# Dense gate construction in `routing_and_gates`: a third of the gated one-hot octets moved from ScalarE to GpSimd

A Trainium2 kernel in raw Bass, reviewed for correctness before it was run.

## The reference

~~~python
import math
import jax, jax.numpy as jnp
from jax import lax
import numpy as np
D_MODEL = 1024
BATCH = 1
SEQ = 256
DEPTH = 1
DEC_BATCH = 1
DEC_SEQ = 512
PAST_LEN = 128
GRID_W = 64
N_HEADS = 16
N_KV_HEADS = 4
HEAD_DIM = 64
ATTN_Q_WIDTH = N_HEADS * HEAD_DIM
ATTN_KV_WIDTH = N_KV_HEADS * HEAD_DIM
ROPE_THETA = 10000.0
Q_BLOCK = 128
SG_WIDTH = 1024
SG_GROUPS = 8
SG_GROUP_DIM = SG_WIDTH // SG_GROUPS
SG_CHUNK = 128
N_BRANCHES = 2
IN_SPLITS = (ATTN_Q_WIDTH,
             ATTN_Q_WIDTH + ATTN_KV_WIDTH,
             ATTN_Q_WIDTH + 2 * ATTN_KV_WIDTH,
             ATTN_Q_WIDTH + 2 * ATTN_KV_WIDTH + 2 * SG_WIDTH)
IN_WIDTH = ATTN_Q_WIDTH + 2 * ATTN_KV_WIDTH + 2 * SG_WIDTH + N_BRANCHES * D_MODEL
N_MEM = 256
XA_HEADS = 4
XA_HEAD_DIM = D_MODEL // XA_HEADS
PEER_HEADS = 8
PEER_N_KEYS = 128
PEER_N_EXPERTS = PEER_N_KEYS * PEER_N_KEYS
PEER_D_KEY = 256
PEER_HALF = PEER_D_KEY // 2
PEER_TOPK = 16
PEER_TOKEN_BLOCK = 128
EPS = 1e-6
kernel_name = 'hybrid_gqa_sgu_peer_encoder'
def rmsnorm(x, g):
    x32 = x.astype(jnp.float32)
    y = x32 * lax.rsqrt(jnp.mean(x32 * x32, axis=-1, keepdims=True) + EPS)
    return (y * g.astype(jnp.float32)).astype(x.dtype)
def axial_rope_tables(n_tokens):
    rows = n_tokens // GRID_W
    row_pos = jnp.repeat(jnp.arange(rows, dtype=jnp.float32), GRID_W)
    col_pos = jnp.tile(jnp.arange(GRID_W, dtype=jnp.float32), rows)
    n_freq = HEAD_DIM // 4
    inv_freq = ROPE_THETA ** (-jnp.arange(n_freq, dtype=jnp.float32) / n_freq)
    ang_r = row_pos[:, None] * inv_freq[None, :]
    ang_c = col_pos[:, None] * inv_freq[None, :]
    return jnp.cos(ang_r), jnp.sin(ang_r), jnp.cos(ang_c), jnp.sin(ang_c)
def _rotate(x, cos, sin):
    x1, x2 = jnp.split(x, 2, axis=-1)
    c = cos[None, :, None, :]
    s = sin[None, :, None, :]
    return jnp.concatenate([x1 * c - x2 * s, x2 * c + x1 * s], axis=-1)
def apply_axial_rope(x, cos_r, sin_r, cos_c, sin_c):
    x32 = x.astype(jnp.float32)
    xr, xc = jnp.split(x32, 2, axis=-1)
    out = jnp.concatenate([_rotate(xr, cos_r, sin_r), _rotate(xc, cos_c, sin_c)], axis=-1)
    return out.astype(x.dtype)
def block_attention(q, k, v):
    B, S = q.shape[0], q.shape[1]
    n_blk = S // Q_BLOCK
    grp = N_HEADS // N_KV_HEADS
    scale = 1.0 / math.sqrt(HEAD_DIM)
    qb = q.reshape(B, n_blk, Q_BLOCK, N_KV_HEADS, grp, HEAD_DIM).transpose(1, 0, 3, 4, 2, 5)
    def one_block(q_blk):
        s = jnp.einsum('bkgqd,bskd->bkgqs', q_blk, k).astype(jnp.float32) * scale
        p = jax.nn.softmax(s, axis=-1).astype(v.dtype)
        return jnp.einsum('bkgqs,bskd->bkgqd', p, v)
    o = lax.map(one_block, qb)
    return o.transpose(1, 0, 4, 2, 3, 5).reshape(B, S, ATTN_Q_WIDTH)
def spatial_gating(z, norm_g, w_s, b_s):
    B, S = z.shape[0], z.shape[1]
    u, v = jnp.split(z, 2, axis=-1)
    v = rmsnorm(v, norm_g)
    vc = v.reshape(B, S // SG_CHUNK, SG_CHUNK, SG_GROUPS, SG_GROUP_DIM)
    sv = jnp.einsum('gpq,bnqgc->bnpgc', w_s, vc) + b_s.T[:, :, None]
    return u * sv.reshape(B, S, SG_WIDTH)
def cross_attention(h, mem_n, wq, wkv, wo):
    B, S = h.shape[0], h.shape[1]
    M = mem_n.shape[1]
    q = (h @ wq).reshape(B, S, XA_HEADS, XA_HEAD_DIM)
    k, v = jnp.split(mem_n @ wkv, 2, axis=-1)
    k = k.reshape(B, M, XA_HEADS, XA_HEAD_DIM)
    v = v.reshape(B, M, XA_HEADS, XA_HEAD_DIM)
    s = jnp.einsum('bshd,bmhd->bhsm', q, k).astype(jnp.float32) * (1.0 / math.sqrt(XA_HEAD_DIM))
    p = jax.nn.softmax(s, axis=-1).astype(v.dtype)
    o = jnp.einsum('bhsm,bmhd->bshd', p, v).reshape(B, S, D_MODEL)
    return o @ wo
def peer_ffn(h, w_q, sub_k1, sub_k2, e_down, e_up):
    B, S, D = h.shape
    n_tok = B * S
    hb = h.reshape(n_tok // PEER_TOKEN_BLOCK, PEER_TOKEN_BLOCK, D)
    def one_block(xb):
        n = xb.shape[0]
        q = (xb @ w_q).reshape(n, PEER_HEADS, PEER_D_KEY)
        q1, q2 = jnp.split(q, 2, axis=-1)
        s1 = jnp.einsum('nhd,hkd->nhk', q1, sub_k1).astype(jnp.float32)
        s2 = jnp.einsum('nhd,hkd->nhk', q2, sub_k2).astype(jnp.float32)
        v1, i1 = lax.top_k(s1, PEER_TOPK)
        v2, i2 = lax.top_k(s2, PEER_TOPK)
        cand = (v1[..., :, None] + v2[..., None, :]).reshape(n, PEER_HEADS, PEER_TOPK * PEER_TOPK)
        top_s, top_c = lax.top_k(cand, PEER_TOPK)
        e1 = jnp.take_along_axis(i1, top_c // PEER_TOPK, axis=-1)
        e2 = jnp.take_along_axis(i2, top_c % PEER_TOPK, axis=-1)
        idx = e1 * PEER_N_KEYS + e2
        g = jax.nn.softmax(top_s, axis=-1).astype(xb.dtype)
        act = jax.nn.gelu(jnp.einsum('nhkd,nd->nhk', e_down[idx], xb))
        return jnp.einsum('nhk,nhkd->nd', g * act, e_up[idx])
    return lax.map(one_block, hb).reshape(B, S, D)
def encoder_layer(x, mem, norm_mix_g, w_in, q_norm_g, k_norm_g, sg_norm_g, sg_w, sg_b,
                  w_attn_o, w_sg_o, w_out, norm_xa_g, norm_mem_g, wq_xa, wkv_xa, wo_xa,
                  norm_ffn_g, w_peer_q, peer_k1, peer_k2, expert_down, expert_up):
    B, S = x.shape[0], x.shape[1]
    h = rmsnorm(x, norm_mix_g)
    proj = h @ w_in
    q, k, v, z_sg, gate_logits = jnp.split(proj, IN_SPLITS, axis=-1)
    q = rmsnorm(q.reshape(B, S, N_HEADS, HEAD_DIM), q_norm_g)
    k = rmsnorm(k.reshape(B, S, N_KV_HEADS, HEAD_DIM), k_norm_g)
    v = v.reshape(B, S, N_KV_HEADS, HEAD_DIM)
    cos_r, sin_r, cos_c, sin_c = axial_rope_tables(S)
    q = apply_axial_rope(q, cos_r, sin_r, cos_c, sin_c)
    k = apply_axial_rope(k, cos_r, sin_r, cos_c, sin_c)
    attn_branch = block_attention(q, k, v) @ w_attn_o
    sg_branch = spatial_gating(jax.nn.gelu(z_sg), sg_norm_g, sg_w, sg_b) @ w_sg_o
    g_attn, g_sg = jnp.split(jax.nn.sigmoid(gate_logits), N_BRANCHES, axis=-1)
    x = x + (g_attn * attn_branch + g_sg * sg_branch) @ w_out
    x = x + cross_attention(rmsnorm(x, norm_xa_g), rmsnorm(mem, norm_mem_g), wq_xa, wkv_xa, wo_xa)
    x = x + peer_ffn(rmsnorm(x, norm_ffn_g), w_peer_q, peer_k1, peer_k2, expert_down, expert_up)
    return x
def setup_inputs(seed: int = 0) -> dict:
    key = jax.random.key(seed)
    ks = jax.random.split(key, 32)
    f32 = jnp.float32
    def nrm(k, shape, scale):
        return jax.random.normal(k, shape, dtype=f32) * scale
    def gain(k, shape):
        return 1.0 + 0.02 * jax.random.normal(k, shape, dtype=f32)
    return {
        'x_prompt': nrm(ks[0], (BATCH, SEQ, D_MODEL), 1.0),
        'x_sample': nrm(ks[1], (DEC_BATCH, DEC_SEQ, D_MODEL), 1.0),
        'mem_prompt': nrm(ks[2], (BATCH, N_MEM, D_MODEL), 1.0),
        'mem_sample': nrm(ks[3], (DEC_BATCH, N_MEM, D_MODEL), 1.0),
        'norm_mix_g': gain(ks[4], (DEPTH, D_MODEL)),
        'w_in': nrm(ks[5], (DEPTH, D_MODEL, IN_WIDTH), D_MODEL ** -0.5),
        'q_norm_g': gain(ks[6], (DEPTH, HEAD_DIM)),
        'k_norm_g': gain(ks[7], (DEPTH, HEAD_DIM)),
        'sg_norm_g': gain(ks[8], (DEPTH, SG_WIDTH)),
        'sg_w': nrm(ks[9], (DEPTH, SG_GROUPS, SG_CHUNK, SG_CHUNK), 0.5 * SG_CHUNK ** -0.5),
        'sg_b': 1.0 + nrm(ks[10], (DEPTH, SG_GROUPS, SG_CHUNK), 0.1),
        'w_attn_o': nrm(ks[11], (DEPTH, ATTN_Q_WIDTH, D_MODEL), ATTN_Q_WIDTH ** -0.5),
        'w_sg_o': nrm(ks[12], (DEPTH, SG_WIDTH, D_MODEL), SG_WIDTH ** -0.5),
        'w_out': nrm(ks[13], (DEPTH, D_MODEL, D_MODEL), D_MODEL ** -0.5),
        'norm_xa_g': gain(ks[14], (DEPTH, D_MODEL)),
        'norm_mem_g': gain(ks[15], (DEPTH, D_MODEL)),
        'wq_xa': nrm(ks[16], (DEPTH, D_MODEL, D_MODEL), D_MODEL ** -0.5),
        'wkv_xa': nrm(ks[17], (DEPTH, D_MODEL, 2 * D_MODEL), D_MODEL ** -0.5),
        'wo_xa': nrm(ks[18], (DEPTH, D_MODEL, D_MODEL), D_MODEL ** -0.5),
        'norm_ffn_g': gain(ks[19], (DEPTH, D_MODEL)),
        'w_peer_q': nrm(ks[20], (DEPTH, D_MODEL, PEER_HEADS * PEER_D_KEY), D_MODEL ** -0.5),
        'peer_k1': nrm(ks[21], (DEPTH, PEER_HEADS, PEER_N_KEYS, PEER_HALF), PEER_HALF ** -0.5),
        'peer_k2': nrm(ks[22], (DEPTH, PEER_HEADS, PEER_N_KEYS, PEER_HALF), PEER_HALF ** -0.5),
        'expert_down': nrm(ks[23], (DEPTH, PEER_N_EXPERTS, D_MODEL), D_MODEL ** -0.5),
        'expert_up': nrm(ks[24], (DEPTH, PEER_N_EXPERTS, D_MODEL), 0.5),
        'final_norm_g': gain(ks[25], (D_MODEL,)),
    }
def reference(x_prompt, x_sample, mem_prompt, mem_sample, norm_mix_g, w_in, q_norm_g, k_norm_g,
              sg_norm_g, sg_w, sg_b, w_attn_o, w_sg_o, w_out, norm_xa_g, norm_mem_g, wq_xa, wkv_xa,
              wo_xa, norm_ffn_g, w_peer_q, peer_k1, peer_k2, expert_down, expert_up, final_norm_g):
    xp = x_prompt
    xs = x_sample
    for l in range(DEPTH):
        params = (norm_mix_g[l], w_in[l], q_norm_g[l], k_norm_g[l], sg_norm_g[l], sg_w[l], sg_b[l],
                  w_attn_o[l], w_sg_o[l], w_out[l], norm_xa_g[l], norm_mem_g[l], wq_xa[l], wkv_xa[l],
                  wo_xa[l], norm_ffn_g[l], w_peer_q[l], peer_k1[l], peer_k2[l], expert_down[l],
                  expert_up[l])
        xp = encoder_layer(xp, mem_prompt, *params)
        xs = encoder_layer(xs, mem_sample, *params)
    y_prompt = rmsnorm(xp, final_norm_g)
    y_sample = rmsnorm(xs, final_norm_g)
    return (y_prompt, y_sample)
_drawn_inputs = setup_inputs
def setup_inputs(seed=0):
    import zlib
    import numpy as np
    out = dict(_drawn_inputs(seed))
    spreads = {}
    factors = {'q_norm_g': 5.885,
     'k_norm_g': 6.486,
     'sg_norm_g': 3.93,
     'norm_xa_g': 5.134,
     'norm_mem_g': 4.058,
     'final_norm_g': 7.861,
     'norm_ffn_g': 5.814}
    for name, (base, spread) in spreads.items():
        noise = np.random.default_rng([zlib.crc32(name.encode()), seed]).standard_normal(out[name].shape)
        drawn = base * np.exp(spread * noise) if base else spread * noise
        out[name] = __import__('jax').numpy.asarray(drawn.astype(out[name].dtype))
    for name, factor in factors.items():
        out[name] = (out[name] * factor).astype(out[name].dtype)
    return out
~~~

## The kernel before

This version passed the check below.

Parts that the change does not touch are left out, as marked.

~~~python
from contextlib import ExitStack
import numpy as np
import concourse.bass as bass
from concourse import mybir
F32 = mybir.dt.float32
F32R = mybir.dt.float32r
I32 = mybir.dt.int32
BF16 = mybir.dt.bfloat16
U32 = mybir.dt.uint32
ALU = mybir.AluOpType
ACT = mybir.ActivationFunctionType
AX_X = mybir.AxisListType.X
P = 128
D = 1024
KB = D // P
CH = 512
HK = KB // 2
SAMPLE, PROMPT = 512, 256
NT = (SAMPLE + PROMPT) // P
TOK = NT * P
NH, NKV, HD = 16, 4, 64
MEM = 256
XH, XD = 4, 256
NM = MEM // P
G_SG = 8
PH, NK, TOPK = 8, 128, 16
NE = PH * TOPK
EPS = 1e-6
LOWEST = -3.4e38
ND = 3
NG = NT - ND
DENSE = ND * P
BW = 4
BB = 2 * BW
NBODY = NK // BB
WT = 32
NPR = PROMPT // P * NE
RAW = 4
W_KV, W_Q, W_U, W_VS, W_GA, W_GS = 0, 1, 3, 5, 7, 9
W_AO, W_SO, W_OUT, W_XKV, W_XQ, W_XO, W_PQ, W_END = 11, 13, 15, 17, 21, 23, 25, 29
# ... lines 41 to 49 left out
PAIRED = [(cb // 2, (cb % 2) * 2 * P, cb % 2 == 0, cb, slice(0, 2 * P), 2 * (cb // 2) + 2) for cb in range(4)]
class Pool:
# ... lines 52 to 79 left out
    def sb(self, name, shape, dt=F32):
        return self.ctx.enter_context(self.nc.sbuf_tensor(Pool.unique(name), shape, dt))
    def sem(self, name):
        handle = self.nc.alloc_semaphore(name=Pool.unique(name))
        Pool.stage.append(handle)
        return handle
    def kept(self, name):
        return Pool.semaphores.enter_context(self.nc.semaphore(name))
class Rows:
    K = 6
# ... lines 90 to 112 left out
class Stream:
    KEPT = (*range(2, 12), *range(46, 58))
    def __init__(self, nc, ctx, wall):
# ... lines 116 to 120 left out
        self.rests = nc.dram_tensor("weight_rests", (len(self.KEPT), P, HK, CH), F32).ap()
# ... lines 122 to 133 left out
    def rest(self, sp, h):
        if self.is_loaded(h):
            sp.wait_ge(self.hi_done, h + 1)
            sp.wait_ge(self.lo_stored[h % 2], 16 * self.of_slot(2 * W_END - 1 - (h + 1) % 2, self.is_stored))
            sp.dma_start(self.lo[:, h % 2].bitcast(F32), self.rests[self.KEPT.index(h - 2 * W_END)]).then_inc(self.lo_loaded[h % 2], 16)
            return
        sp.wait_ge(self.lo_done, self.made(h))
        if self.is_stored(h):
            sp.dma_start(self.rests[self.KEPT.index(h)], self.lo[:, h % 2].bitcast(F32)).then_inc(self.lo_stored[h % 2], 16)
    def load(self, sp, first, end):
        for h in range(first, end):
# ... lines 145 to 318 left out
class Choice:
    HERE = 3
    WIDE = 4
    SPLIT = WIDE * TOPK
    NC = SPLIT + (TOPK - WIDE) * WIDE
    LOOK = 2 * 2 * TOPK
# ... lines 325 to 354 left out
    def link(self, dve, last):
        last.then_inc(self.chain, 1)
        self.links += 1
        dve.wait_ge(self.chain, self.links)
    def rank(self, dve, r, aside=lambda: None):
        NT, pos, shifted, part_b, start = self.NT, self.pos, self.shifted, self.part_b, self.start
# ... lines 361 to 393 left out
        if r >= 1:
# ... lines 395 to 406 left out
            if u == 0:
                dve.wait_ge(self.place_done, 1)
            if u >= 2:
                dve.wait_ge(self.looked_up, u - 1)
            dve.tensor_tensor(self.pick[:, u % 2], part_b[:].rearrange("p h s j -> p (h s j)").unsqueeze(1).broadcast_to(
                (P, TOPK, self.LOOK)), self.place[:], ALU.is_equal).then_inc(self.marked, 1)
            dve.wait_ge(self.marked, u + 1)
    def shift(self, dve):
        g = self.GATE.rearrange("p t (h j) -> p (t h) j", j=TOPK)
        self.link(dve, dve.tensor_copy(self.gsum[:], g[:, :, 0]))
        dve.tensor_tensor(g, g, self.gsum[:].unsqueeze(2).broadcast_to((P, self.NT * PH, TOPK)), ALU.subtract).then_inc(
            self.g_shift, 1)
    def soften(self, act):
        act.wait_ge(self.g_shift, 1)
        act.activation(self.GATE, self.GATE, ACT.Exp).then_inc(self.g_exp, 1)
    def finish(self, dve):
# ... lines 423 to 430 left out
        self.link(dve, dve.reciprocal(self.gsum[:], self.gsum[:]))
        dve.tensor_tensor(g, g, self.gsum[:].unsqueeze(2).broadcast_to((P, self.NT * PH, TOPK)), ALU.mult).then_inc(
            self.listed, 1)
    def look_up(self, pool, r):
# ... lines 435 to 463 left out
def mixer_inputs(nc, block, st, q, bg, x_in, T, Y, qT, kT, v_sb, lin, tr, A, U, GA, GS, stage, ident, gains, choice=None, norm=None, routed=None):
    NT, H = q.nt, q.h0
    Y = Y[:, q.t0:q.t0 + NT, :]
    Pool.next_stage()
    with ExitStack() as ctx:
# ... lines 469 to 479 left out
        STG = 3
        SOFTEN = 5
# ... lines 482 to 486 left out
        NQ = 3 * NT
        NALL = 11 * NT
        spills = [n for n in range(NQ, NALL) if not 5 * NT <= n < 7 * NT]
        SETS = 4 // NT
# ... lines 491 to 516 left out
        def _(pe):
# ... lines 518 to 522 left out
            def qk_turn(n):
                pe.wait_ge(roped, n + 1)
                if n >= 2:
                    pe.wait_ge(copied, n - 1)
                for b in range(4):
                    last = pe.transpose(tr[:, n % 2, b * P:(b + 1) * P], rope[:, n % 2, b * P:(b + 1) * P], ident[:])
# ... lines 529 to 534 left out
        def _(act):
# ... lines 536 to 545 left out
            def copy(n):
# ... lines 547 to 549 left out
                dst = (kT[:, :, t * P:(t + 1) * P] if c == 0 else
                       qT[:, 4 * (c - 1):4 * c, t * P:(t + 1) * P])
                act.activation(dst, src, ACT.Copy).then_inc(copied, 1)
            for c in range(11):
                if 1 <= c <= 3:
# ... lines 555 to 585 left out
        def _(dve):
# ... lines 587 to 591 left out
            if q.first:
                st.split_lo(dve, 1)
            dve.wait_ge(small_in, 64)
            dve.tensor_scalar(qg[:], qg[:], HD ** -0.5, None, ALU.mult).then_inc(table_done, 1)
            dve.wait_ge(table_done, 1)
# ... lines 597 to 680 left out
        def _(pool):
# ... lines 682 to 686 left out
            for dst, src in ((cos[:], A["cos"]),
                             (sin[:], A["sin"]), (qg[:], A["qg"].broadcast_to((P, HD))),
                             (kg[:], A["kg"].broadcast_to((P, HD)))):
                pool.dma_start(dst, src).then_inc(small_in, 16)
            if not q.first:
                for r in range(choice.HERE, choice.units + 1):
# ... lines 693 to 695 left out
        def projected(eng):
            eng.wait_ge(copied, NQ)
            eng.wait_ge(o.freed, NALL)
        def spills_done(eng):
# ... lines 700 to 702 left out
def attention(nc, block, tag, bg, T, ident, lin, tr, units, heads, outs, width_of, scores_of, crossed):
    with ExitStack() as ctx:
        m = Pool(nc, ctx)
        KMAX = max(width_of(u) for u in units)
# ... lines 707 to 712 left out
        N = len(units)
# ... lines 714 to 718 left out
        def _(pe):
# ... lines 720 to 727 left out
            def turn(u):
                pe.wait_ge(normed, u + 1)
                if u >= 3:
                    pe.wait_ge(copied, u - 2)
                for kb in range(width_of(units[u]) // P):
                    last = pe.transpose(lin[:, 3 + u % 3, kb * P:(kb + 1) * P],
                                        probs[:, u % 3, kb * P:(kb + 1) * P], ident[:])
                last.then_inc(turned, 1)
            def values(u):
                pe.wait_ge(copied, u + 1)
                h, t = head_of[units[u][:2]], units[u][2]
                for p in (p for p in outs if p["head"] == h):
# ... lines 740 to 756 left out
        def _(act):
# ... lines 758 to 764 left out
            def copy(u):
# ... lines 766 to 769 left out
                act.activation(pT[:, u % 3, 0:kbs, :],
                               lin[:, 3 + u % 3, 0:kbs * P].rearrange("p (k q) -> p k q", k=kbs),
                               ACT.Copy).then_inc(copied, 1)
            for step in range(N + 4):
                for n, p in enumerate(banks):
# ... lines 775 to 814 left out
def self_attention(nc, block, q, bg, T, qT, kT, v_sb, ident, lin, tr, projected):
    with ExitStack() as ctx:
# ... lines 817 to 829 left out
        def _(pe):
# ... lines 831 to 843 left out
            def turn(p):
                for e in range(2):
                    pe.wait_ge(normed, 2 * p + e + 1)
                    if p >= 1:
                        pe.wait_ge(copied, 2 * p - 1 + e)
                    for kb in range(q.nt):
                        last = pe.transpose(lin[:, 4 + e, kb * P:(kb + 1) * P],
                                            probs[:, p % 3, e, kb * P:(kb + 1) * P], ident[:])
                    last.then_inc(turned, 1)
            def values(p):
                n, t = pairs[p]
                kv = kv_of(n)
                pe.wait_ge(copied, 2 * p + 2)
                if t == 0 and n >= 2:
                    pe.wait_ge(out_lo, n - 1)
# ... lines 859 to 876 left out
        def _(act):
# ... lines 878 to 885 left out
            def copy(p):
# ... lines 887 to 889 left out
                for e in range(2):
                    act.wait_ge(turned, 2 * p + e + 1)
                    act.activation(pT[:, p % 2, e, 0:kbs, :],
                                   lin[:, 4 + e, 0:kbs * P].rearrange("p (k q) -> p k q", k=kbs),
                                   ACT.Copy).then_inc(copied, 1)
            for step in range(N + 4):
                for n in range(NH // 2):
# ... lines 897 to 934 left out
def mixer_outputs(nc, block, st, q, bg, x_in, T, Y, G, lin, tr, A, U, GA, GS, ident, cleared, attended, spills_done):
    NT, H = q.nt, q.h0 + 2 * W_AO
    X, Y = Y, Y[:, q.t0:q.t0 + NT, :]
    with ExitStack() as ctx:
        m = Pool(nc, ctx)
        norm = Norm(nc, ctx, "sg", Y, NT)
        M = G[:, 0:NM, :]
# ... lines 942 to 945 left out
        RING = NT
# ... lines 947 to 957 left out
        NO = 2 * NT
# ... lines 959 to 989 left out
        def _(pe):
# ... lines 991 to 993 left out
            norm.wait(pe)
            pe.wait_ge(small_in, 48)
            pe.wait_ge(o.freed, NO)
            for g in range(G_SG):
# ... lines 998 to 1031 left out
        def _(dve):
            def each(j, oo, use):
                for c in range(2):
# ... lines 1035 to 1046 left out
                    if j == 0 and c == 0:
                        dve.wait_ge(small_in, 48)
                        norm.dve(dve, Y, sgn[:])
            def gated(oo, n, t, cols, s):
                dve.tensor_tensor(G[:, t, cols], lin[:, t, :], s, ALU.mult).then_inc(oo.freed, 1)
            def added(oo, n, t, cols, s):
# ... lines 1053 to 1072 left out
        def _(pool):
# ... lines 1074 to 1078 left out
            for dst, src in ((sgn[:], A["sg_gain"].broadcast_to((P, D))), (sgw[:], A["sgw"]), (sgb[:], A["sgb"])):
                pool.dma_start(dst, src).then_inc(small_in, 16)
            bg.pool(pool)
        def mixed(eng):
            eng.wait_ge(o3.freed, NO)
        return norm_m, mixed
def cross_inputs(nc, block, st, q, bg, x_in, T, Y, G, keysT, vals, lin, tr, A, ident, gains, norm_m, mixed, cleared):
    NT, H = q.nt, q.h0 + 2 * W_XKV
    X, Y = Y, Y[:, q.t0:q.t0 + NT, :]
    with ExitStack() as ctx:
        m = Pool(nc, ctx)
        M = G[:, 0:NM, :]
# ... lines 1091 to 1117 left out
        def _(act):
# ... lines 1119 to 1125 left out
            for c in range(2):
                st.split_hi(act, H + 2 * c + 2)
                square_next(2 * c + 2)
                for bank, col, _, cb, cols, need in PAIRED:
                    act.wait_ge(o_k.ready, 4 * c + need)
                    act.activation(keysT[:, 4 * c + cb, :], lin[:, bank, col:col + MEM], ACT.Copy).then_inc(o_k.freed, 1)
                st.split_hi(act, H + 2 * c + 3)
                square_next(2 * c + 3)
# ... lines 1134 to 1170 left out
def cross_attention(nc, block, q, bg, T, G, keysT, vals, ident, lin, tr, crossed):
# ... lines 1172 to 1174 left out
    NB = XD // P
# ... lines 1176 to 1183 left out
def routing(nc, block, st, q, bg, T, Y, G, H, E12, GATE, IDX, lin, tr, A, ident, gains, attended):
    NT, H0 = q.nt, q.h0 + 2 * W_XO
    tiles = slice(q.t0, q.t0 + NT)
    Y = Y[:, tiles, :]
    with ExitStack() as ctx:
# ... lines 1189 to 1199 left out
        NPC = 4
# ... lines 1201 to 1204 left out
        def _(pe):
# ... lines 1206 to 1212 left out
            turn.pe(pe, normed)
            pe.wait_ge(small_in, 48)
            def scores(c, t):
                i = c * NT + t
# ... lines 1217 to 1219 left out
                for j in range(4):
                    last = pe.matmul(tr[:, i % 2, j * NK:(j + 1) * NK], qT[:, j, t * P:(t + 1) * P],
                                     subk[:, 4 * c + j, :], start=True, stop=True)
                last.then_inc(s_ready, 1)
# ... lines 1224 to 1230 left out
        def _(act):
# ... lines 1232 to 1244 left out
            for c in range(NPC):
# ... lines 1246 to 1249 left out
                st.split_hi(act, H0 + 6 + 2 * c)
                for bank, col, _, cb, cols, need in q.features:
                    act.wait_ge(o_q.ready, 4 * c + need)
                    if c >= 1:
                        act.wait_ge(s_ready, NT * c)
                    act.activation(qT[:, cb, cols], lin[:, bank, col:col + q.n],
                                   ACT.Copy).then_inc(o_q.freed, 1)
                st.split_hi(act, H0 + 7 + 2 * c)
            copy(NPC - 1)
        @block.vector
        def _(dve):
# ... lines 1261 to 1273 left out
            st.split_lo(dve, H0 + 5)
            dve.wait_ge(small_in, 48)
            for r in range(NT):
                last = dve.tensor_tensor(H[:, r, :], G[:, r, :], row[:], ALU.mult)
# ... lines 1278 to 1285 left out
        def _(pool):
            attended(pool)
            for dst, src in ((row[:], A["ffn_row"].broadcast_to((P, D))),
                             (subk[:], A["subk"]), (iota[:], A["iota"])):
                pool.dma_start(dst, src).then_inc(small_in, 16)
            pool.wait_ge(small_in, 48)
            pool.tensor_copy(choice.place[:], iota[:].unsqueeze(2).broadcast_to((P, TOPK, choice.LOOK))).then_inc(
                choice.place_done, 1)
            for r in range(choice.HERE):
                choice.look_up(pool, r)
# ... lines 1296 to 1300 left out
def routing_and_gates(nc, block, st, q, bg, T, Y, G, H, E12, GATE, IDX, WD, lin, tr, A, ident, gains, attended):
# ... lines 1302 to 1304 left out
    with ExitStack() as ctx:
        m = Pool(nc, ctx)
        peer = m.sb("peer", [P, NK * WT])
        qT = peer[:, :4 * 4 * P].rearrange("p (b n) -> p b n", b=4)
        norm = Norm(nc, ctx, "ffn", Y, NT, peer[:, 0:D])
        pairs = m.sb("pairs", [P, ND, 3, P])
        row = pairs[:].rearrange("p t j n -> p (t j n)")[:, 0:D]
        turn = Turn(nc, ctx, "ffnt", G, T, lin, ident, gains[:, 3, :], NT)
        subk = peer[:, 4 * 4 * P:].rearrange("p (j k) -> p j k", k=NK)
        iota = m.sb("iota", [P, TOPK])
        LOOK = 2 * 2 * TOPK
        place = m.sb("place", [P, TOPK, LOOK], BF16)
        begun = bg.done
        score_rows = [G[:].rearrange("p t (u j k) -> p (t u) j k", u=2, j=4),
                      bg.ring[:].rearrange("p t (u j k) -> p (t u) j k", u=2, j=4)]
        left = m.sb("left", [P, 4, NK])
        best, ids = m.sb("best", [P, 2, 4, TOPK]), m.sb("ids", [P, 2, 4, TOPK], U32)
        id_b = m.sb("id_b", [P, 3, 4, TOPK], BF16)
        WIDE = 4
        SPLIT = WIDE * TOPK
        NC = SPLIT + (TOPK - WIDE) * WIDE
        cand, cleft = m.sb("cand", [P, 2, 2, NC]), m.sb("cleft", [P, 2, NC])
        pos, shifted = m.sb("pos", [P, 2, TOPK], U32), m.sb("shifted", [P, 2, 2, TOPK], U32)
        part_b, start = m.sb("part_b", [P, 2, 2, TOPK], BF16), m.sb("start", [P, 2, TOPK])
        pick = m.sb("pick", [P, 2, TOPK, LOOK], BF16)
        gsum = m.sb("gsum", [P, NT * PH])
        small_in, chain, place_done, keys_done = (
            m.sem(f"rt_{x}") for x in ("small_in", "chain", "place_done", "keys_done"))
        halved, paired, ids_read, marked, looked_up, adding = (
            m.sem(f"rt_{x}") for x in ("halved", "paired", "ids_read", "marked", "looked_up", "adding"))
        keys, keys_b = m.sb("keys", [P, NK]), m.sb("keys_b", [P, NK, 2], BF16)
        OCT = 8
        pairs_b = m.sb("pairs_b", [P, ND, P], BF16)
        mark1 = m.sb("mark1", [P, 2, OCT // 2, NK, 2], BF16)
        hot1 = bg.ring[:, 4:6].rearrange("p i (n e) -> p i n e", n=OCT)
        hot2 = st.hi[:].rearrange("p s k c -> p (s k c)").rearrange("p (i n e) -> p i n e", i=4, n=OCT)
        stage = [x.rearrange("p (e t) -> p e t", t=WT) for x in (peer[:], st.raw[:].rearrange("p i k c -> p (i k c)"))]
        stored = [m.kept(f"dg_stored{i}") for i in range(2)]
        QUADS, OCTS, PER = P // 4, P // OCT, P // WT
        turned, copied, softened = (m.sem(f"dg_{x}") for x in ("turned", "copied", "softened"))
        stamped, gated, bank_free, bank_ready = (m.sem(f"dg_{x}") for x in ("stamped", "gated", "bank_free", "bank_ready"))
        o_x, o_q = Outputs(nc, ctx, "xo"), Outputs(nc, ctx, "pq")
        s_ready, s_copied, g_shift, g_exp, h_done = (
            m.sem(x) for x in ("s_ready", "s_copied", "g_shift", "g_exp", "h_done"))
        NPC = 4
        UNITS = NPC * NT
        raw_d = G[:].rearrange("p b (k e) -> p b k e", k=KB)
        raw_u = bg.ring[:, 0:RAW]
        d_in, u_in = ([m.kept(f"ex_{x}_in{i}") for i in range(RAW)] for x in "du")
        listed = m.sem("dg_listed")
        GATHERED, DENSE_TILES = 0, (1, 2, 3)
        order = [(c, t) for c in range(NPC) for t in (1, 2)] + [(c, 3) for c in range(NPC)] + [(c, 0) for c in range(NPC)]
        scored = [(c, t) for c in range(NPC - 1) for t in range(NT)] + [(NPC - 1, t) for t in (1, 2, 3, 0)]
        ROUTED = [1 + max(u for u, x in enumerate(order) if x[1] == t) for t in (*DENSE_TILES, GATHERED)]
        PER_UNIT = 6
        NEXT = OCTS - 2
        AFTER = {1: 2, 2: 4 * PER_UNIT, 3: ND * OCTS - 1}
        EARLY, ROWS_XO, ROWS_FIRST = 3, 8, 14
        def scores_at(c, t):
            return score_rows[c // 2][:, c % 2 * NT + t]
        @block.sync
        def _(sp):
            st.load(sp, H0 + 2, H0 + 2 * (W_END - W_XO) + 2)
            def store(i, x):
                n = i * PER + x
                sp.wait_ge(bank_free, (WT // 4) * (n + 1))
                sp.dma_start(WD[n], stage[x % 2]).then_inc(stored[x % 2], 16)
            for i in range(ND):
                for x in range(PER):
                    store(i, x)
                    if (i, x) == (1, 2):
                        sp.wait_ge(halved, 1 + max(u for u, (c, _) in enumerate(order) if c <= 1))
                        for b in range(RAW):
                            sp.dma_start(raw_d[:, b], A["downT"][b]).then_inc(d_in[b], 16)
                    if (i, x) == (2, 1):
                        sp.wait_ge(halved, UNITS)
                        for b in range(RAW):
                            sp.dma_start(raw_u[:, b], A["up"][b * P:(b + 1) * P, :]).then_inc(u_in[b], 16)
        @block.tensor
        def _(pe):
# ... lines 1385 to 1391 left out
            turn.pe(pe, normed)
            pe.wait_ge(small_in, 64)
            made = []
            def scores(c, t):
# ... lines 1396 to 1400 left out
                for j in range(4):
                    last = pe.matmul(tr[:, i % 2, j * NK:(j + 1) * NK], qT[:, j, t * P:(t + 1) * P],
                                     subk[:, 4 * c + j, :], start=True, stop=True)
                last.then_inc(s_ready, 1)
# ... lines 1405 to 1410 left out
            def turn_pairs(i):
# ... lines 1412 to 1414 left out
                if i >= 2:
                    pe.wait_ge(copied, i - 1)
                for j in range(3):
                    src = GATE[:, t, :] if j == 2 else E12[:, t, j, :]
                    last = pe.transpose(lin[:, 4 + i % 2, j * P:(j + 1) * P], src, ident[:])
                last.then_inc(turned, 1)
            turn_pairs(0)
            for i in range(ND):
                for x in range(QUADS):
                    if x == 2 * NEXT and i + 1 < ND:
                        turn_pairs(i + 1)
                    n = i * QUADS + x
                    pe.wait_ge(gated, n // 2 + 1)
                    if n >= 4:
                        pe.wait_ge(bank_free, n - 3)
                    for k in range(4):
                        o, slot = x // 2, 4 * (x % 2) + k
                        last = pe.matmul(lin[:, n % 4, :].rearrange("p (e t) -> p t e", t=4)[:, k, :], hot2[:, o % 4, slot, :].bitcast(F32),
                                         hot1[:, o % 2, slot, :], start=True, stop=True, skip_group_check=True)
                    last.then_inc(bank_ready, 1)
        @block.scalar
        def _(act):
# ... lines 1437 to 1449 left out
            for c in range(NPC):
# ... lines 1451 to 1456 left out
                st.split_hi(act, H0 + 6 + 2 * c)
                for bank, col, _, cb, cols, need in q.features:
                    act.wait_ge(o_q.ready, 4 * c + need)
                    if c >= 1:
                        act.wait_ge(s_ready, NT * c)
                    act.activation(qT[:, cb, cols], lin[:, bank, col:col + q.n],
                                   ACT.Copy).then_inc(o_q.freed, 1)
                st.split_hi(act, H0 + 7 + 2 * c)
            copy(NPC - 1)
            def soften(i):
                t = (*DENSE_TILES, GATHERED)[i]
                act.wait_ge(g_shift, i + 1)
                act.activation(GATE[:, t, :], GATE[:, t, :], ACT.Exp).then_inc(g_exp, 1)
            def gate(i, r):
                n = i * OCTS + r
                act.wait_ge(stamped, n + 1)
                if n >= 2:
                    act.wait_ge(bank_ready, 2 * n - 2)
                for k in range(OCT):
                    col = OCT * r + k
                    last = act.activation(hot1[:, r % 2, k, :], mark1[:, r % 2, k // 2, :, k % 2], ACT.Copy,
                                          scale=pairs[:, i, 2, col:col + 1])
                last.then_inc(gated, 1)
            def unload(i, x):
                n, b = i * QUADS + x, x // (WT // 4)
                s, t0 = b % 2, 4 * (x % (WT // 4))
                if t0 == 0 and i * PER + b >= 2:
                    act.wait_ge(stored[s], 16 * ((i * PER + b) // 2))
                act.wait_ge(bank_ready, n + 1)
                act.activation(stage[s][:, :, t0:t0 + 4], lin[:, n % 4, :].rearrange("p (e t) -> p e t", t=4),
                               ACT.Copy).then_inc(bank_free, 1)
            def copy_pairs(i):
                act.wait_ge(turned, i + 1)
                act.activation(pairs_b[:, i, :], lin[:, 4 + i % 2, 0:P], ACT.Copy)
                act.activation(pairs[:, i].rearrange("p j n -> p (j n)"), lin[:, 4 + i % 2, 0:3 * P], ACT.Copy).then_inc(
                    copied, 1)
            soften(0)
            copy_pairs(0)
            for i in range(ND):
                act.wait_ge(copied, i + 1)
                for r in range(OCTS + 1):
                    for late, n in AFTER.items():
                        if r < OCTS and i * OCTS + r == n:
                            soften(late)
                    if r < OCTS:
                        gate(i, r)
                    if r == NEXT and i + 1 < ND:
                        copy_pairs(i + 1)
                    if r > 0:
# ... lines 1506 to 1508 left out
        def _(dve):
            links = 0
            def link(*instructions):
                nonlocal links
                for x in instructions:
                    x.then_inc(chain, 1)
                    links += 1
                dve.wait_ge(chain, links)
            for c in range(2):
                bg.dve(dve, ROWS_XO)
# ... lines 1519 to 1532 left out
            st.split_lo(dve, H0 + 5)
            dve.wait_ge(small_in, 64)
            dve.tensor_tensor(H[:, NG - 1, :], G[:, GATHERED, :], row, ALU.mult).then_inc(h_done, 1)
            def pick_experts(r, aside=lambda: None):
                rows = []
                if r < UNITS:
                    dve.wait_ge(s_copied, scored.index(order[r]) + 1)
                    sc = scores_at(*order[r])
                    if r >= 2:
# ... lines 1542 to 1574 left out
                    dve.wait_ge(halved, r + 1)
                if r >= 1:
                    u = r - 1
                    dve.tensor_scalar(shifted[:, 0], pos[:], 4, None, ALU.logical_shift_right)
                    link(dve.tensor_scalar(shifted[:, 1], pos[:], 2, None, ALU.logical_shift_right))
                    a_, b_ = part_b[:, :, 0, :], part_b[:, :, 1, :]
                    skip = SPLIT - WIDE * WIDE
                    link(dve.scalar_tensor_tensor(out=a_, in0=shifted[:, 1], scalar=float(-skip // WIDE),
                                                  in1=shifted[:, 0], op0=ALU.add, op1=ALU.max))
                    link(dve.tensor_scalar(start[:], a_, float(WIDE), float(skip), ALU.mult, ALU.add))
                    link(dve.scalar_tensor_tensor(out=start[:], in0=a_, scalar=float(TOPK), in1=start[:],
                                                  op0=ALU.mult, op1=ALU.min))
                    link(dve.scalar_tensor_tensor(out=b_, in0=pos[:], scalar=0.0, in1=start[:], op0=ALU.add,
                                                  op1=ALU.subtract))
                    if u == 0:
                        dve.wait_ge(place_done, 1)
                    if u >= 2:
                        dve.wait_ge(looked_up, u - 1)
                    dve.tensor_tensor(pick[:, u % 2], part_b[:].rearrange("p h s j -> p (h s j)").unsqueeze(1).broadcast_to(
                        (P, TOPK, LOOK)), place[:], ALU.is_equal).then_inc(marked, 1)
                    aside()
                    dve.wait_ge(marked, u + 1)
            def shift(i):
                t = (*DENSE_TILES, GATHERED)[i]
                v, top = GATE[:, t, :].rearrange("p (h j) -> p h j", j=TOPK), gsum[:, i * PH:(i + 1) * PH]
                link(dve.tensor_copy(top, v[:, :, 0]))
                dve.tensor_tensor(v, v, top.unsqueeze(2).broadcast_to((P, PH, TOPK)), ALU.subtract).then_inc(g_shift, 1)
            def finish(i):
                t = (*DENSE_TILES, GATHERED)[i]
                v, total = GATE[:, t, :].rearrange("p (h j) -> p h j", j=TOPK), gsum[:, i * PH:(i + 1) * PH]
                dve.wait_ge(g_exp, i + 1)
                link(dve.tensor_reduce(total, v, AX_X, ALU.add))
                link(dve.reciprocal(total, total))
                dve.tensor_tensor(v, v, total.unsqueeze(2).broadcast_to((P, PH, TOPK)), ALU.mult).then_inc(softened, 1)
            def one_row():
                bg.dve(dve, 1)
            stamps = 0
            def stamp():
                nonlocal stamps
                n = stamps
                i, r = n // OCTS, n % OCTS
                stamps += 1
                if r == 0:
                    dve.wait_ge(copied, i + 1)
                if n >= 4:
                    dve.wait_ge(bank_ready, 2 * n - 6)
                if n == 0:
                    dve.wait_ge(keys_done, 1)
                dve.tensor_tensor(hot2[:, r % 4], keys[:].unsqueeze(1).broadcast_to((P, OCT, NK)),
                                  pairs[:, i, 1, OCT * r:OCT * (r + 1)].unsqueeze(2).broadcast_to((P, OCT, NK)), ALU.is_equal)
                if n >= 2:
                    dve.wait_ge(gated, n - 1)
                two = pairs_b[:, i, OCT * r:OCT * (r + 1)].rearrange("p (o j) -> p o j", j=2)
                last = dve.tensor_tensor(mark1[:, r % 2], keys_b[:].unsqueeze(1).broadcast_to((P, OCT // 2, NK, 2)),
                                         two.unsqueeze(2).broadcast_to((P, OCT // 2, NK, 2)), ALU.is_equal)
                last.then_inc(stamped, 1)
            bg.dve(dve, ROWS_FIRST)
            assert all(st.is_loaded(H0 + h) for h in range(6, 12))
            for r in range(EARLY):
                pick_experts(r, one_row)
            bg.finish(dve)
            for r in range(EARLY, 8):
                pick_experts(r)
            shift(0)
            pick_experts(8)
            finish(0)
            for r in range(9, UNITS + 1):
                if r == 9:
                    shift(1)
# ... lines 1644 to 1650 left out
            shift(3)
            while stamps < ND * OCTS:
                stamp()
            finish(3)
            dve.wait_ge(softened, 4)
            dve.wait_ge(looked_up, UNITS)
            dve.scalar_tensor_tensor(out=IDX[:, NPR:], in0=E12[:, GATHERED, 0, :], scalar=float(NK),
                                     in1=E12[:, GATHERED, 1, :], op0=ALU.mult, op1=ALU.add).then_inc(listed, 1)
        @block.gpsimd
        def _(pool):
            attended(pool)
            for dst, src in ((row, A["ffn_row"].broadcast_to((P, D))),
                             (subk, A["subk"]), (iota[:], A["iota"]), (keys[:], A["keys"])):
                pool.dma_start(dst, src).then_inc(small_in, 16)
            pool.wait_ge(small_in, 64)
            pool.tensor_copy(place[:], iota[:].unsqueeze(2).broadcast_to((P, TOPK, LOOK))).then_inc(place_done, 1)
            pool.tensor_copy(keys_b[:], keys[:].unsqueeze(2).broadcast_to((P, NK, 2))).then_inc(keys_done, 1)
            taken = begun + 2 * ROWS_XO + NT - 1 + ROWS_FIRST
            def more_rows(n):
                nonlocal taken
                taken += n
                bg.pool(pool, min(taken + bg.K, bg.end))
            more_rows(0)
            sums = 0
            for r in range(UNITS + 1):
                u = r
                if r == EARLY:
                    bg.pool(pool, bg.end)
                if u < UNITS:
                    if r < EARLY:
                        more_rows(4)
                    pool.wait_ge(halved, u + 1)
                    v = best[:, u % 2].rearrange("p (h s) a -> p h s a", s=2)
                    for cols, aa, bb in ((slice(0, SPLIT), slice(0, WIDE), slice(0, TOPK)),
                                         (slice(SPLIT, NC), slice(WIDE, TOPK), slice(0, WIDE))):
                        shape = (P, 2, aa.stop - aa.start, bb.stop)
                        last = pool.tensor_tensor(cand[:, u % 2, :, cols].rearrange("p h (a b) -> p h a b", b=bb.stop),
                                                  v[:, :, 0, aa].unsqueeze(3).broadcast_to(shape),
                                                  v[:, :, 1, bb].unsqueeze(2).broadcast_to(shape), ALU.add)
                    last.then_inc(paired, 1)
                    pool.tensor_copy(id_b[:, u % 3], ids[:, u % 2]).then_inc(ids_read, 1)
                    if r < EARLY:
                        more_rows(1)
                u = r - 1
                if u >= 0:
                    pool.wait_ge(marked, u + 1)
                    pool.wait_ge(ids_read, u + 1)
                    pv = pick[:, u % 2].rearrange("p a (s j) -> p s a j", s=4)
                    pool.tensor_tensor(pv, pv, id_b[:, u % 3].unsqueeze(3).broadcast_to((P, 4, TOPK, TOPK)),
                                       ALU.mult).then_inc(adding, 1)
                    for half in (8, 4, 2):
                        sums += 1
                        pool.wait_ge(adding, sums)
                        pool.tensor_tensor(pick[:, u % 2, 0:half], pick[:, u % 2, 0:half], pick[:, u % 2, half:2 * half],
                                           ALU.add).then_inc(adding, 1)
                    sums += 1
                    pool.wait_ge(adding, sums)
                    c, t = order[u]
                    x = pick[:, u % 2].rearrange("p a (h s j) -> p a h s j", h=2, s=2)
                    pool.tensor_tensor(E12[:, t, :, 2 * c * TOPK:2 * (c + 1) * TOPK].rearrange("p s (h j) -> p h s j", h=2),
                                       x[:, 0], x[:, 1], ALU.add).then_inc(looked_up, 1)
                    if r < EARLY:
                        more_rows(1)
        def gated_all(eng):
            eng.wait_ge(bank_free, ND * QUADS)
            eng.wait_ge(listed, 1)
        def gates_stored(eng):
            for i in range(2):
                eng.wait_ge(stored[i], 16 * ND * PER // 2)
    return raw_d, raw_u, d_in, u_in, bg.ring[:, RAW:RAW + 2], bg.arrived, gated_all, gates_stored
def experts(nc, block, st, first_blocks, T, Y, H, IDX, dots, GATE, WD, lin, tr, A, outs):
    with ExitStack() as ctx:
        m = Pool(nc, ctx)
        raw_d, raw_u, d_in, u_in, free, arrived, gated_all, gates_stored = first_blocks
        spare, more = st.raw[:].rearrange("p i k c -> p (i k c)").rearrange("p (r d) -> p r d", d=D), m.sb("rows", [P, 4, D])
        rows = [(spare if k < 4 else more)[:, k % 4, :] for k in range(8)]
        wd = m.sb("wd", [P, 2, DENSE // WT, BW, WT])
        d_hi, d_lo = (x[:, 0].rearrange("p a c -> p (a c)").rearrange("p (i k e) -> p i k e", i=2, k=KB) for x in (st.hi, st.lo))
        u_hi, u_lo = (x[:, 1].rearrange("p a c -> p (a c)").rearrange("p (i d) -> p i d", i=2) for x in (st.hi, st.lo))
        gl = m.sb("gl", [P, 2, DENSE])
        c_hi, c_lo = m.sb("c_hi", [P, 2, DENSE], F32R), m.sb("c_lo", [P, 2, DENSE], F32R)
        RB = 4 * BB
        now, dots_now = m.sb("now", [P, 2, 8], I32), m.sb("dots_now", [P, RB])
        squares, final_row = free[:, 0], free[:, 1]
        FRONT = PROMPT // P
# ... lines 1736 to 1747 left out
        SINGLE, MIXED, LAST = NPR // RB, (NPR + NE) // RB, NBODY - 1
# ... lines 1749 to 1971 left out
def layer(nc, A, outs):
    U, GA, GS = (nc.dram_tensor(x, (4, P, D), F32).ap() for x in ("u_rows", "attn_gate_rows", "sg_gate_rows"))
    WD = nc.dram_tensor("dense_gates", (DENSE // WT, P, NK, WT), F32).ap()
    passes = [Pass(0, 0, PROMPT // P), Pass(1, PROMPT // P, SAMPLE // P)]
    with ExitStack() as ctx:
        Pool.begin(ctx)
        m = Pool(nc, ctx)
        lin = ctx.enter_context(nc.psum_tensor("lin", [P, 6, CH], F32))
        tr = ctx.enter_context(nc.psum_tensor("tr", [P, 2, CH], F32))
        Y = m.sb("Y", [P, NT, D])
        GATE, IDX, H = m.sb("GATE", [P, NT, NE]), m.sb("IDX", [P, NPR + NE], I32), m.sb("H", [P, NG, D])
        dots = m.sb("dots", [P, NPR + NE])
        T = m.sb("T_hi", [P, KB, SAMPLE], F32R), m.sb("T_lo", [P, KB, SAMPLE], F32R)
        ident, E12 = m.sb("ident", [P, P]), m.sb("E12", [P, NT, 2, NE])
        x_in = [m.kept(f"x_in{t}") for t in range(NT)]
        with ExitStack() as c1:
# ... lines 1988 to 1991 left out
            G = n.sb("G", [P, 4, D])
# ... lines 1993 to 2032 left out
def kernel(**inputs):
# ... lines 2034 to 2058 left out
    A = {k: nc.dram_tensor(f"in_{k}", v.shape, mybir.dt.from_np(v.dtype), kind="ExternalInput").ap()
         for k, v in arrays.items()}
    outs = [nc.dram_tensor(f"out_{n}", (s, D), F32, kind="ExternalOutput").ap()
# ... lines 2062 to 2067 left out
~~~

## The change

Building the dense gate matrix takes 48 octets of gated one-hots, and ScalarE wrote all of them besides unloading PSUM. The change gives every octet n with n % 6 in (1, 4) to GpSimd, which writes `hot1` directly with a fused `is_equal` and `mult` on `keys` and the fp32 `pairs`. VectorE then skips `mark1` for those octets. ScalarE passes GpSimd's completion on through `gated`, so TensorE still follows one counter, and two table semaphores are merged so that the semaphore count stays the same.

~~~diff
--- before.py
+++ after.py
@@ -1327,10 +1327,10 @@
         pos, shifted = m.sb("pos", [P, 2, TOPK], U32), m.sb("shifted", [P, 2, 2, TOPK], U32)
         part_b, start = m.sb("part_b", [P, 2, 2, TOPK], BF16), m.sb("start", [P, 2, TOPK])
         pick = m.sb("pick", [P, 2, TOPK, LOOK], BF16)
         gsum = m.sb("gsum", [P, NT * PH])
-        small_in, chain, place_done, keys_done = (
-            m.sem(f"rt_{x}") for x in ("small_in", "chain", "place_done", "keys_done"))
+        small_in, chain, tables_done, pool_gated = (
+            m.sem(f"rt_{x}") for x in ("small_in", "chain", "tables_done", "pool_gated"))
         halved, paired, ids_read, marked, looked_up, adding = (
             m.sem(f"rt_{x}") for x in ("halved", "paired", "ids_read", "marked", "looked_up", "adding"))
         keys, keys_b = m.sb("keys", [P, NK]), m.sb("keys_b", [P, NK, 2], BF16)
         OCT = 8
@@ -1358,8 +1358,9 @@
         ROUTED = [1 + max(u for u, x in enumerate(order) if x[1] == t) for t in (*DENSE_TILES, GATHERED)]
         PER_UNIT = 6
         NEXT = OCTS - 2
         AFTER = {1: 2, 2: 4 * PER_UNIT, 3: ND * OCTS - 1}
+        BY_POOL = [n for n in range(ND * OCTS) if n % 6 in (1, 4)]
         EARLY, ROWS_XO, ROWS_FIRST = 3, 8, 14
         def scores_at(c, t):
             return score_rows[c // 2][:, c % 2 * NT + t]
         @block.sync
@@ -1469,8 +1470,13 @@
                 act.activation(GATE[:, t, :], GATE[:, t, :], ACT.Exp).then_inc(g_exp, 1)
             def gate(i, r):
                 n = i * OCTS + r
                 act.wait_ge(stamped, n + 1)
+                if n in BY_POOL:
+                    act.wait_ge(pool_gated, BY_POOL.index(n) + 1)
+                    act.wait_ge(gated, n)
+                    act.sem_inc(gated, 1)
+                    return
                 if n >= 2:
                     act.wait_ge(bank_ready, 2 * n - 2)
                 for k in range(OCT):
                     col = OCT * r + k
@@ -1586,9 +1592,9 @@
                                                   op0=ALU.mult, op1=ALU.min))
                     link(dve.scalar_tensor_tensor(out=b_, in0=pos[:], scalar=0.0, in1=start[:], op0=ALU.add,
                                                   op1=ALU.subtract))
                     if u == 0:
-                        dve.wait_ge(place_done, 1)
+                        dve.wait_ge(tables_done, 1)
                     if u >= 2:
                         dve.wait_ge(looked_up, u - 1)
                     dve.tensor_tensor(pick[:, u % 2], part_b[:].rearrange("p h s j -> p (h s j)").unsqueeze(1).broadcast_to(
                         (P, TOPK, LOOK)), place[:], ALU.is_equal).then_inc(marked, 1)
@@ -1618,11 +1624,14 @@
                     dve.wait_ge(copied, i + 1)
                 if n >= 4:
                     dve.wait_ge(bank_ready, 2 * n - 6)
                 if n == 0:
-                    dve.wait_ge(keys_done, 1)
-                dve.tensor_tensor(hot2[:, r % 4], keys[:].unsqueeze(1).broadcast_to((P, OCT, NK)),
+                    dve.wait_ge(tables_done, 2)
+                last = dve.tensor_tensor(hot2[:, r % 4], keys[:].unsqueeze(1).broadcast_to((P, OCT, NK)),
                                   pairs[:, i, 1, OCT * r:OCT * (r + 1)].unsqueeze(2).broadcast_to((P, OCT, NK)), ALU.is_equal)
+                if n in BY_POOL:
+                    last.then_inc(stamped, 1)
+                    return
                 if n >= 2:
                     dve.wait_ge(gated, n - 1)
                 two = pairs_b[:, i, OCT * r:OCT * (r + 1)].rearrange("p (o j) -> p o j", j=2)
                 last = dve.tensor_tensor(mark1[:, r % 2], keys_b[:].unsqueeze(1).broadcast_to((P, OCT // 2, NK, 2)),
@@ -1662,24 +1671,37 @@
             for dst, src in ((row, A["ffn_row"].broadcast_to((P, D))),
                              (subk, A["subk"]), (iota[:], A["iota"]), (keys[:], A["keys"])):
                 pool.dma_start(dst, src).then_inc(small_in, 16)
             pool.wait_ge(small_in, 64)
-            pool.tensor_copy(place[:], iota[:].unsqueeze(2).broadcast_to((P, TOPK, LOOK))).then_inc(place_done, 1)
-            pool.tensor_copy(keys_b[:], keys[:].unsqueeze(2).broadcast_to((P, NK, 2))).then_inc(keys_done, 1)
+            pool.tensor_copy(place[:], iota[:].unsqueeze(2).broadcast_to((P, TOPK, LOOK))).then_inc(tables_done, 1)
+            pool.tensor_copy(keys_b[:], keys[:].unsqueeze(2).broadcast_to((P, NK, 2))).then_inc(tables_done, 1)
             taken = begun + 2 * ROWS_XO + NT - 1 + ROWS_FIRST
             def more_rows(n):
                 nonlocal taken
                 taken += n
                 bg.pool(pool, min(taken + bg.K, bg.end))
             more_rows(0)
+            def gate(r, hooks):
+                for n in (6 * (r - 9) + x for x in hooks):
+                    if n in BY_POOL:
+                        i, o = n // OCTS, n % OCTS
+                        pool.wait_ge(copied, i + 1)
+                        pool.wait_ge(bank_ready, 2 * n - 2)
+                        for k in range(OCT):
+                            col = OCT * o + k
+                            last = pool.tensor_scalar(hot1[:, o % 2, k, :], keys[:], pairs[:, i, 0, col:col + 1],
+                                                      pairs[:, i, 2, col:col + 1], ALU.is_equal, ALU.mult)
+                        last.then_inc(pool_gated, 1)
             sums = 0
             for r in range(UNITS + 1):
                 u = r
                 if r == EARLY:
                     bg.pool(pool, bg.end)
                 if u < UNITS:
                     if r < EARLY:
                         more_rows(4)
+                    if r >= 9:
+                        gate(r, (0, 1, 2, 3))
                     pool.wait_ge(halved, u + 1)
                     v = best[:, u % 2].rearrange("p (h s) a -> p h s a", s=2)
                     for cols, aa, bb in ((slice(0, SPLIT), slice(0, WIDE), slice(0, TOPK)),
                                          (slice(SPLIT, NC), slice(WIDE, TOPK), slice(0, WIDE))):
@@ -1690,8 +1712,10 @@
                     last.then_inc(paired, 1)
                     pool.tensor_copy(id_b[:, u % 3], ids[:, u % 2]).then_inc(ids_read, 1)
                     if r < EARLY:
                         more_rows(1)
+                if r >= 9:
+                    gate(r, (4,) if r < UNITS else (0, 1, 2, 3, 4))
                 u = r - 1
                 if u >= 0:
                     pool.wait_ge(marked, u + 1)
                     pool.wait_ge(ids_read, u + 1)
@@ -1710,8 +1734,10 @@
                     pool.tensor_tensor(E12[:, t, :, 2 * c * TOPK:2 * (c + 1) * TOPK].rearrange("p s (h j) -> p h s j", h=2),
                                        x[:, 0], x[:, 1], ALU.add).then_inc(looked_up, 1)
                     if r < EARLY:
                         more_rows(1)
+                    if r >= 9:
+                        gate(r, (5,))
         def gated_all(eng):
             eng.wait_ge(bank_free, ND * QUADS)
             eng.wait_ge(listed, 1)
         def gates_stored(eng):
~~~

## The check

The check is the build for the chip, then a run in the instruction-level simulator with its race detector on. The run must end, and the outputs must be finite and agree with the reference within bounds. The ways it can end:

A. it passes
B. a data race: two accesses to the same memory (SBUF, PSUM or DRAM) that nothing orders, a PSUM bank conflict among them
C. a semaphore race: a wait that different increments can meet, or an increment or clear that is not ordered with a wait and can change what the wait sees
D. deadlock or hang: instructions wait on each other for ever, whether the build finds the cycle, the simulator stops, or the run times out
E. NaN or inf turns up in an output or on the way
F. wrong values: finite, but they differ from the reference by more than the check allows
G. a read of memory that was never written or still holds another tile's data, or an access out of bounds
H. the build refuses the kernel: no space, an operand or instruction that the hardware rules do not allow, or a check of the builder such as low-precision accumulation
I. the chip stops the program with an error

## The review, before the run

**Coverage and counts.** `OCTS` is 16 and `ND` is 3, so n runs over 0..47 and `BY_POOL` is 1, 4, 7, ..., 46, which is 16 octets. GpSimd visits 6(r-9)+x for r = 9..16. Only x = 1 and x = 4 match, and at r = 16 the tuple `(0, 1, 2, 3, 4)` covers 43 and 46. `pool_gated` reaches 16 in list order, which matches `BY_POOL.index(n) + 1`. `stamped` still rises once per octet, now from the `hot2` write when n is in `BY_POOL`.

**`gated`, now raised in two ways.** A sequencer increment could overtake activations still running. `act.wait_ge(gated, n)` comes before `act.sem_inc(gated, 1)`, so all earlier gates have completed and the value is exactly n. The next activation is issued afterwards. PE's wait for n+1 therefore covers `hot2` through `stamped` and `hot1` through `pool_gated`.

**`hot1[n % 2]`.** GpSimd waits `bank_ready >= 2 * n - 2`, meaning octet n-2 has been read, the same condition ScalarE uses. The write by ScalarE at n-2 is ordered through PE. ScalarE at n+2 waits for PE to read octet n, which follows `pool_gated`. For n = 1 the wait is for 0 and is trivially met.

**First use of ring rows 4:6.** GpSimd's n = 1 write no longer follows `stamped`. It follows `copied >= 1`, which comes after PE's first pair transposes. Those read the softened GATE, so they should wait on `softened`, raised by `finish(0)`, and that call stands after `bg.finish(dve)`. Score rows use only ring rows 0..3, since the index is at most 7 with two per row.

**`mark1`.** ScalarE alone reads it. A non-GpSimd stamp waits `gated >= n - 1`, so the last ScalarE reader of that slot is done even when n-2 belonged to GpSimd.

**`hot2`.** Its wait on `bank_ready >= 2 * n - 6` is unchanged and comes before the early return.

**Deadlock: the place that deserves the least trust.** GpSimd is in order, and its gates now sit among the waits on `halved` and `marked`.
- `PER_UNIT = 6` and the `more_rows` calls of 4, 1 and 1 indicate six asides per unit, so unit r should stamp 6(r-9)..6(r-9)+5. The calling lines are not shown.
- Gate x = 1 needs octet 6(r-9)-1, stamped in unit r-1. It runs before the wait on `halved`, so VectorE's stamp x = 3, which needs gate x = 1, can proceed.
- Gate x = 4 needs octet x = 2 of the same unit. Stamp x = 4 waits for octet x = 0 (stamp 16 also for `copied >= 2`, which comes after ScalarE's gate 14), so VectorE can reach `marked`. VectorE does not need this lookup before unit r+2.
- Gate 16 needs `copied >= 2`, which comes after ScalarE's gate 14. Gate 34 at r = 14 needs `copied >= 3`, which comes after gate 30 and `looked_up >= 12`, reached at r = 12. Neither needs a later GpSimd step.
- At r = 16 gate 46 needs octet 44. VectorE's stamps up to 47 need gates only up to 45, and `shift(3)` needs nothing from GpSimd. ScalarE's `soften(3)` at 47 is then released.
- ScalarE's wait for gate n needs the unload of octet n-4, done in its iteration n-3.

**`tables_done`.** Both increments come from GpSimd in order, `place` first and `keys_b` second. VectorE waits 1 and then 2.

**GpSimd inputs.** `keys` is loaded before `small_in` reaches 64. `pairs` has a separate block per i and is covered by `copied`. The last of eight in-order writes raises `pool_gated`, the same pattern as `paired`.

**Shapes and rules.** `hot1[:, o % 2, k, :]` is [P, 128], like `keys`. The two [P, 1] scalars are both fp32, and all operands are in SBUF, as the Trainium skill's PSUM page requires of GpSimd. No buffer is added. The remaining build risk is whether `sem_inc` and `is_equal` in GpSimd's `tensor_scalar` are accepted.

**Numerics.** (key == e1) * gate gives the same values as the bf16 mark scaled by the gate. Ids 0..127 are exact in both dtypes, and `hot2` already compares the same fp32 `pairs`.

Chances: A 0.86, B 0.02, C 0.02, D 0.05, E 0.005, F 0.01, G 0.005, H 0.025, I 0.005.

Forecast: A

## The result

The version passed the check.

## An earlier try

An earlier version of this change failed with a semaphore race:

~~~text
SemaphoreRace: Activation (I-13435) increments semaphore 163:dg_gated from 1 to 2 and is not ordered after DVE (I-14665)'s wait for it >= 1, which can be met by Activation (I-13432) (incremented it to 1) and also by this update: on hardware the wait may pass after either.
~~~

From that version to this one:

~~~diff
--- before.py
+++ after.py
@@ -1467,18 +1467,19 @@
             def soften(i):
                 t = (*DENSE_TILES, GATHERED)[i]
                 act.wait_ge(g_shift, i + 1)
                 act.activation(GATE[:, t, :], GATE[:, t, :], ACT.Exp).then_inc(g_exp, 1)
             def gate(i, r):
                 n = i * OCTS + r
                 act.wait_ge(stamped, n + 1)
                 if n in BY_POOL:
                     act.wait_ge(pool_gated, BY_POOL.index(n) + 1)
+                    act.wait_ge(gated, n)
                     act.sem_inc(gated, 1)
                     return
                 if n >= 2:
                     act.wait_ge(bank_ready, 2 * n - 2)
                 for k in range(OCT):
                     col = OCT * r + k
                     last = act.activation(hot1[:, r % 2, k, :], mark1[:, r % 2, k // 2, :, k % 2], ACT.Copy,
                                           scale=pairs[:, i, 2, col:col + 1])
                 last.then_inc(gated, 1)
~~~

## Why

**The forwarded count in `gated`.** The earlier try decides this place. There the `BY_POOL` branch of ScalarE's `gate` waited for `pool_gated` and went straight to `act.sem_inc(gated, 1)`. The detector reported an increment "from 1 to 2" that was "not ordered after DVE (I-14665)'s wait for it >= 1".

`gated` rises by one per octet, so the update from 0 to 1 is octet 0's last activation and the update from 1 to 2 is octet 1's `sem_inc`. VectorE's wait for 1 is `dve.wait_ge(gated, n - 1)` at n = 2. The Trainium skill's PSUM page says that semaphore ops run on the sequencer, which waits only for earlier instructions to be dispatched, not completed. `sem_inc` could therefore supply the first count while octet 0's activations were still reading `mark1[:, 0]`, the slot that stamp 2 overwrites.

The line `act.wait_ge(gated, n)` closes this. Only ScalarE raises `gated`, so at least n there means that all of octets 0..n-1 have counted. The increment to n+1 then cannot stand in for a smaller one. The next activation is issued after it, so later counts stay in order too. The only difference shown between the two versions is this line, and this version passed.

**What one count covers.** For its one-hot operands TensorE waits only for `gated` at `n // 2 + 1`, where n counts quads. For a GpSimd octet, ScalarE first passes `act.wait_ge(stamped, n + 1)`, which covers `hot2`, and then `pool_gated`, which covers `hot1`. `BY_POOL.index(n) + 1` matches the order in which GpSimd produces 1, 4, ..., 46. Branching before the `stamped` wait would have let TensorE read `hot2` unordered with its write (not run).

**Reuse of `hot1` and `mark1`.** GpSimd's `pool.wait_ge(bank_ready, 2 * n - 2)` counts two quads for each of octets 0..n-2. The previous reader of slot n % 2 is therefore finished. Two less would admit octet n-2 still being read (not run). For `mark1`, `gated >= n - 1` covers every earlier ScalarE reader of the slot, also when octet n-2 went to GpSimd and left the slot untouched.

**`stamped`.** On `BY_POOL` octets the increment moves to the `hot2` write. Returning without it would leave the count short, so that a later wait of ScalarE on `stamped` is never met (not run).

**Order of GpSimd's work.** Stamp x = 3 of a unit waits for `gated` at 6(r-9)+2, so it needs gate x = 1. That gate stands before `pool.wait_ge(halved, u + 1)`. Stamp x = 0 of the next unit needs gate x = 4, which stands before `pool.wait_ge(marked, u + 1)`. Each gate stands before the wait on VectorE named with it. The run ended, so no cycle arose.

**Numbers.** `is_equal` then `mult` gives the gate or zero, as the Copy scaled by `pairs` does on a 0/1 mark. Ids below 128 are exact in bf16 and fp32. The outputs agreed within the bounds.

**Not settled.** The lines that call `stamp` inside a unit and the waits at the head of `turn_pairs` are left out above. The exact slack against a hang, and the full chain from `bg.finish(dve)` to GpSimd's first write in ring rows 4:6, therefore rest on the pass. No run moves a GpSimd gate to another position, and no timing is shown, so the gain in speed is not shown either.

## On a chip

No chip run is shown. The Trainium skill's SBUF page says a VectorE instruction with two SBUF inputs and a GpSimd instruction that reads SBUF block each other on the shared port. The `hot2` and `mark1` comparisons can therefore stall against GpSimd's gates, and the pass leaves the real speed open.

## The review in hindsight

The forecast was right. The step that decided it was the one on `gated`: "A sequencer increment could overtake activations still running." The review then found `act.wait_ge(gated, n)` in front of `act.sem_inc(gated, 1)` and concluded that the value there is exactly n. The earlier try failed on precisely this hazard, and the only shown difference is that line.

The counts for `pool_gated`, `bank_ready` and `mark1` were worked out from the printed lines and hold. At least three steps rested on inference. Six asides per unit were read off `PER_UNIT = 6` and the `more_rows` calls, the wait of `turn_pairs` on `softened` was supposed ("should wait"), and the iteration in which ScalarE unloads an octet was taken as given. Their lines are left out above, the first gap was stated openly, and the pass contradicts none of these inferences. No real flaw shows.

## What to carry to other kernels

When one engine forwards another engine's completion with a bare semaphore increment, check that a wait or an explicit drain first covers its own earlier completions counted on that same semaphore. The increment runs on the sequencer and can land before engine instructions already issued have completed, so a waiter can count the wrong event; the earlier try failed on exactly this. When work moves to another engine, recount every semaphore that the old path raised, and check that one forwarded count still covers every buffer its waiters read.
